# A change to a kernel

A Trainium2 kernel in Tile. Each change is traced through the code before it is run; then its result is given, and at the end why.

## The inputs

From the reference program:

~~~python
D_MODEL = 1024
BATCH = 1
SEQ = 512
DEPTH = 2
CHUNK = 64
Q_BLOCK = 128
N_A_LAYERS = DEPTH // 2
N_B_LAYERS = DEPTH - N_A_LAYERS
A_HEADS = 8
A_HEAD_DIM = D_MODEL // (2 * A_HEADS)
B_HEADS = 16
B_HEAD_DIM = D_MODEL // B_HEADS
LEFT_CHUNKS = 8
BAND_CHUNKS = LEFT_CHUNKS + 1
MAX_REL_DIST = 256
D_FF = -(-8 * D_MODEL // (3 * 256)) * 256
ROPE_THETA = 10000.0
LN_EPS = 1e-5
SUBLN_EPS = 1e-5
DEEPNORM_ALPHA = (2 * DEPTH) ** 0.25
DEEPNORM_BETA = (8 * DEPTH) ** -0.25
DEPTH_2 = 1
D_MIX = D_MODEL
D_A = D_MIX // 2
D_B = D_MIX - D_A
A_HEADS_2 = 4
A_BLOCK = 128
A_HEAD_DIM_2 = D_A // A_HEADS_2
B_HEADS_2 = 4
B_DK = D_B // 2
B_DV = D_B
B_HEAD_K = B_DK // B_HEADS_2
B_HEAD_V = B_DV // B_HEADS_2
B_GATE_RANK = 16
B_GATE_TAU = 16.0
D_FF_2 = 4 * D_MODEL
D_IN = 2 * D_A + 2 * B_DK + 2 * B_DV + B_GATE_RANK
EPS = 1e-6
_drawn_inputs = setup_inputs
def setup_inputs(seed=0):
    out = dict(first_inputs(seed))
    for name, value in second_inputs(seed + 1).items():
        if name != "x":
            out[name + "_2"] = value
    return out
def setup_inputs(seed=0):
    import zlib
    import numpy as np
    out = dict(_drawn_inputs(seed))
    spreads = {}
    factors = {'a_subln_g': 6.804,
     'b_rel_bias': 5.287,
     'gmlp_ln_g_2': 10.06,
     'gmlp_ln_b_2': 24.146,
     'gla_out_g_2': 2.927,
     'gmlp_bs_2': 3.905,
     'gmlp_out_g_2': 3.164}
    for name, (base, spread) in spreads.items():
        noise = np.random.default_rng([zlib.crc32(name.encode()), seed]).standard_normal(out[name].shape)
        drawn = base * np.exp(spread * noise) if base else spread * noise
        out[name] = __import__('jax').numpy.asarray(drawn.astype(out[name].dtype))
    for name, factor in factors.items():
        out[name] = (out[name] * factor).astype(out[name].dtype)
    return out
~~~

## The kernel

This version passes the check below. Parts that the changes do not touch are left out, as marked.

~~~python
import math
from contextlib import ExitStack
import numpy as np
import concourse.bass as bass
import concourse.tile as tile
from concourse import mybir
from concourse._compat import with_exitstack
F32 = mybir.dt.float32
F32R = mybir.dt.float32r
# ... lines 10 to 16 stand in the diff
KT = D // 128
FF, FF2 = 2816, 4096
ALPHA = 4 ** 0.25
# ... lines 20 to 25 stand in the diff
    c, s = np.cos(ang).astype(np.float32), np.sin(ang).astype(np.float32)
    return np.concatenate([c, c, c, c]), np.concatenate([-s, s, -s, s])
class Weights:
    def __init__(self, nc, raw, pairs, specs, n_raw, n_pairs):
# ... lines 30 to 74 stand in the diff
def body(ctx, tc, ins, out, stop=None, dbg=None):
    nc = tc.nc
    ts = lambda i: slice(i * 128, (i + 1) * 128)
    def bcast(src, n):
        return bass.AP(tensor=src.tensor, offset=src.offset, ap=[[0, 128], [1, n]])
    def cols(w, r0, nk, c0, n):
        ld = w.shape[-1]
        return bass.AP(tensor=w.tensor, offset=w.offset + r0 * ld + c0, ap=[[ld, 128], [128 * ld, nk], [1, n]])
    specs, at = [], {}
    def spec(key, w, r0, nk, c0, n, pad=None):
        at[key] = len(specs)
        specs.append((cols(w, r0, nk, c0, n), (nk, pad or n), n if pad else None))
    def rows(key, w, n):
# ... lines 88 to 99 stand in the diff
        for f in range(22):
            spec(("fg", l, f), w, 0, 8, 128 * f, 128)
            spec(("fu", l, f), w, 0, 8, FF + 128 * f, 128)
# ... lines 103 to 114 stand in the diff
    for n, c0 in (("zq", 1024), ("zk", 1280)):
        for f in range(2):
            spec((n, f), win, 0, 8, c0 + 128 * f, 128)
    spec("zlr", win, 0, 8, 2560, 16, 128)
# ... lines 119 to 123 left out
    for f in range(32):
        spec(("f1", f), ins["w_ff1_2"], 0, 8, 128 * f, 128)
    rows("f2", ins["w_ff2_2"], 32)
    const = ctx.enter_context(tc.tile_pool(name="const", bufs=1))
    raw = ctx.enter_context(tc.tile_pool(name="raw", bufs=3))
# ... lines 129 to 141 stand in the diff
                            channel_multiplier=1)
    ones = const.tile([128, 1], F32, name="ones")
    nc.vector.memset(ones, 1.0)
    mhalf = const.tile([128, 8], F32, name="mhalf")
    nc.vector.memset(mhalf, -0.5)
    gb = const.tile([128, 2, D], F32, name="gb")
    def rsqrt(r, v, scale, eps):
        n = v.shape[-1]
        u = small.tile([128, 8], F32, name="rs_in")
        nc.vector.tensor_scalar(u[:, :n], v, scale, eps, op0=OP.mult, op1=OP.add)
        nc.gpsimd.tensor_tensor(r, u[:, :n], mhalf[:, :n], op=OP.pow)
    def passes(ps, lhs, rhs, first, last, lsel, rsel):
        for n, (a, b) in enumerate(((0, 0), (0, 1), (1, 0))):
            nc.tensor.matmul(ps, lhs[a][lsel], rhs[b][rsel], start=first and n == 0, stop=last and n == 2)
# ... lines 156 to 164 stand in the diff
            p = bank(4, 128)
            for k in range(4):
                nc.tensor.transpose(p[:, k, :], y[:, ts(4 * c + k)], ident)
            hi, lo = (w[:, 4 * c:4 * c + 4, ts(t)] for w in (xh, xl))
# ... lines 169 to 195 stand in the diff
            self.key, self.order, self.operand = key, list(order), operand
            self.banks, self.act = {}, {}
        def __call__(self, k, t):
            if t not in self.banks:
                self.banks[t] = [bank(), bank()]
            if k not in self.act:
                self.act[k] = self.operand(k)
            w = W.get(at[self.key, k])
            act = self.act[k]
            first, last = k == self.order[0], k == self.order[-1]
            for n, (a, b) in enumerate(((0, 0), (0, 1), (1, 0))):
                for c in range(2):
                    nc.tensor.matmul(self.banks[t][c], act[a][:, ts(t)], w[b][:, 0, c * 512:(c + 1) * 512],
# ... lines 209 to 216 stand in the diff
        for t in range(NT):
            for n, k in enumerate(o.order[-tail:]):
                o(k, t)
                if t == NT - 1:
                    o.done(k)
# ... lines 222 to 227 stand in the diff
            for k in range(KT):
                passes(p[:, a:b], w, (xh, xl), k == 0, k == KT - 1, (slice(None), k), (slice(None), k, slice(a, b)))
        early = [bank() for _ in keys[:lead]]
# ... lines 231 to 316 stand in the diff
                                         accum_out=st[:, 2 + m:3 + m])
                nc.vector.reciprocal(st[:, 4:6], st[:, 2:4])
                nc.vector.tensor_tensor(st[:, 6:7], st[:, 5:6], lam[:, 3:4], op=OP.mult)
                nc.scalar.activation(e[:, 1, :n], e[:, 1, :n], AF.Copy, scale=st[:, 6:7])
# ... lines 321 to 323 left out
            def transposes(h, i):
# ... lines 325 to 328 left out
                hi, lo = (a[:, 0:i + 1, ts(i)] for a in aT)
                nc.scalar.activation(hi, p[:, :i + 1], AF.Copy)
                nc.vector.tensor_tensor(lo, p[:, :i + 1], hi.bitcast(F32), op=OP.subtract)
            o_, ss = {}, {}
            def values_product(h):
                p = bank()
                for j in range(NT):
                    q0 = min(128 * j, 256)
                    passes(p[:, q0:], V[h // 2], aT, j == 0, j == NT - 1,
# ... lines 338 to 344 stand in the diff
            def norm_sums(h):
                p = bank()
                for i in range(NT):
                    nc.tensor.matmul(p[:, i:i + 1], o_[h][1][:, ts(i)], ones, start=True, stop=True)
                r = small.tile([128, 4], F32, name="a_r")
# ... lines 350 to 377 stand in the diff
            lo = pool.tile([128, S], F32R, name="sl")
            nc.scalar.activation(hi, src[:, k], AF.Copy)
# ... lines 380 to 388 stand in the diff
                f = n // 2
                if n % 2 == 0:
                    gate[f] = sp.tile([128, S], F32, name="gate")
                    nc.scalar.activation(gate[f], p, AF.Silu)
                else:
                    nc.vector.tensor_tensor(h[:, f], p, gate.pop(f), op=OP.mult)
# ... lines 395 to 402 stand in the diff
            ext = persist.tile([16, 640], F32, name="ext")
            tab = ins["b_rel_bias"]
            nc.gpsimd.dma_start(ext[:, 255:640], bass.AP(tensor=tab.tensor, offset=tab.offset, ap=[[513, 16], [1, 385]]))
            nc.vector.tensor_copy(ext[:, 0:255], ext[:, 255:256].to_broadcast([16, 255]))
# ... lines 407 to 416 stand in the diff
                                                        ap=[[0, 128], [1, 640]]))
                nc.gpsimd.dma_start(t, bass.AP(tensor=copies.tensor, offset=copies.offset + 128 * 640 * hd + 127,
# ... lines 419 to 459 stand in the diff
                nc.vector.tensor_tensor_reduce(e[:, :n], p[:, :n], bias[hd][:, S - n:], 1.0, NEG, OP.add, OP.max,
                                               st[:, 0:1])
                nc.vector.tensor_scalar(st[:, 1:2], st[:, 0:1], -1.0, None, op0=OP.mult)
                nc.scalar.activation(e[:, :n], e[:, :n], AF.Exp, bias=st[:, 1:2], accum_out=st[:, 2:3])
                nc.vector.reciprocal(st[:, 3:4], st[:, 2:3])
                nc.scalar.activation(e[:, :n], e[:, :n], AF.Copy, scale=st[:, 3:4])
                soft[hd, i] = e
            def transposes(hd, i):
                e = soft.pop((hd, i))
# ... lines 469 to 475 stand in the diff
                j, m = hd // 2, hd % 2
# ... lines 477 to 507 stand in the diff
        rsqrt(st[:, 1:2], st[:, 0:1], 1.0 / D, eps)
        nc.vector.scalar_tensor_tensor(dst, src, st[:, 1:2], g, op0=OP.mult, op1=OP.mult)
    def add_rms(t, banks, g, m):
        st = small.tile([128, 4], F32, name="ar_st")
# ... lines 512 to 515 left out
        for c in range(2):
            sl = slice(c * 512, (c + 1) * 512)
            nc.vector.scalar_tensor_tensor(m[:, sl], banks[c], st[:, 3:4], g[:, sl], op0=OP.mult, op1=OP.mult)
            nc.vector.tensor_tensor(x[t][:, sl], x[t][:, sl], m[:, sl], op=OP.add)
    def mixers(mb, tails):
        wt = es2.enter_context(tc.tile_pool(name="m_const", bufs=1))
        load = lambda t, src, n: nc.gpsimd.dma_start(t, bcast(src, n))
        glng, glnb, goutg, boutg = (wt.tile([128, 512], F32, name=n) for n in ("glng", "glnb", "goutg", "boutg"))
        bs = wt.tile([128, 4], F32, name="bs")
        wT = tuple(wt.tile([128, 4, 128], F32R, name=f"wT{q}") for q in "hl")
# ... lines 526 to 529 left out
        nc.gpsimd.dma_start(gbias, bass.AP(tensor=ins["gla_gate_b_2"].tensor, offset=ins["gla_gate_b_2"].offset,
                                           ap=[[1, 128], [128, 2]]))
# ... lines 532 to 534 left out
        gw2 = g_es.enter_context(tc.tile_pool(name="gla_w", bufs=2))
# ... lines 536 to 552 left out
        nc.gpsimd.dma_start(bs, bass.AP(tensor=ins["gmlp_bs_2"].tensor, offset=ins["gmlp_bs_2"].offset,
                                        ap=[[1, 128], [128, 4]]))
# ... lines 555 to 562 left out
        def gates():
# ... lines 564 to 566 left out
            A, B, C, E, F = (tp.tile([128, 2, S], F32, name=f"gt{n}") for n in "ABCEF")
# ... lines 568 to 624 left out
        bt = {}
        def outputs(t):
            b = gw2.tile([128, 2, 2, 128], F32, name="bt")
# ... lines 628 to 646 left out
        def mix_transposed(t, src, dst, k0):
            p = bank(4, 128)
            for k in range(4):
                nc.tensor.transpose(p[:, k], src[:, ts(k)], ident)
            hi, lo = (w[:, k0:k0 + 4, ts(t)] for w in dst)
            nc.scalar.activation(hi, p, AF.Copy)
            nc.vector.tensor_tensor(lo, p, hi.bitcast(F32), op=OP.subtract)
# ... lines 654 to 670 left out
        M = {}
        def open_gmlp():
            g_es.close()
            mp = es2.enter_context(tc.tile_pool(name="gmlp", bufs=1))
            M["w"] = es2.enter_context(tc.tile_pool(name="gmlp_w", bufs=2))
# ... lines 676 to 688 left out
        def evac_v(t, p):
# ... lines 690 to 698 left out
            hi, lo = (w[:, t] for w in M["v"])
# ... lines 700 to 706 left out
        def evac_u(t, p):
# ... lines 708 to 710 left out
            st = small.tile([128, 2], F32, name="gu_st")
            nc.scalar.activation(u, a, AF.Square, accum_out=st[:, 0:1])
            rsqrt(st[:, 1:2], st[:, 0:1], 1.0 / 512, EPS_2)
            nc.vector.scalar_tensor_tensor(a, a, st[:, 1:2], goutg, op0=OP.mult, op1=OP.mult)
            gm[t] = a
# ... lines 716 to 729 stand in the diff
            later(13 + h // 2, spatial, h)
        run_slots()
        def operand(k):
# ... lines 733 to 737 left out
        atr(0)
        atr(1)
        for k in o.order[:4]:
# ... lines 741 to 792 stand in the diff
    load_gb(ins["post_mix_g_2"], ins["pre_ff_g_2"])
    def finish_mix(t, banks):
        ys[t] = yp2.tile([128, D], F32, name="y")
# ... lines 796 to 802 stand in the diff
    hs = es3.enter_context(tc.tile_pool(name="hs2", bufs=5))
    h = hp.tile([128, 32, S], F32, name="h2")
# ... lines 805 to 816 stand in the diff
        "w_ff1_2", "w_ff2_2", "post_ff_g_2"]
def kernel(**inputs):
    import concourse.bacc as _bacc
# ... lines 820 to 824 left out
    ins = {n: nc.dram_tensor("in_" + n, a.shape, mybir.dt.from_np(a.dtype), kind="ExternalInput").ap()
# ... lines 826 to 831 left out
~~~

## The check

Each version is built for the chip and then run in the instruction-level simulator with its race detector on. The run must end, and the outputs must be finite and agree with the reference within bounds. A version can fail by a data race, a semaphore race, a deadlock, NaN or inf, wrong values, a read of memory that it has not written, or a refusal by the build. The simulator fills memory that was never written with NaN and refuses most reads of bytes that still belong to an earlier tile. Tile gives a tile its slot at its first write; tiles of one tag take their slots in the order in which the code first writes them, while other ready work may be reordered; a deadlock over slots is found when the kernel is built.

## Change 1, to the kernel above

~~~diff
--- before.py
+++ after.py
@@ -10,7 +10,7 @@
 AF = mybir.ActivationFunctionType
 OP = mybir.AluOpType
 AX = mybir.AxisListType
-PE = mybir.EngineType.PE
+PE, SP = mybir.EngineType.PE, mybir.EngineType.SP
 PSUM = bass.MemoryType.PSUM
 S, D = 512, 1024
 NT = S // 128
@@ -20,6 +20,9 @@
 LAMBDA_INIT = 0.8 - 0.6 * math.exp(-0.3 * 0)
 NEG = float(np.finfo(np.float32).min)
 EPS_LN, EPS_2 = 1e-5, 1e-6
+A_ORDER = (0, 8, 1, 2, 3, 9, 4, 5, 10, 6, 7, 11)
+B_ORDER = A_ORDER
+A_RATE, B_RATE = 3.7, 2.15
 def _rope():
     inv = np.float32(10000.0) ** (-np.arange(0, 64, 2, dtype=np.float32) / np.float32(64))
     ang = inv[:, None].astype(np.float32) * np.arange(S, dtype=np.float32)[None, :]
@@ -30,45 +33,51 @@
         self.nc, self.raw, self.pairs, self.specs = nc, raw, pairs, specs
         self.n_raw, self.n_pairs = n_raw, n_pairs
         self.loaded, self.split, self.released = 0, 0, 0
-        self.r, self.p = {}, {}
-    def _load(self):
+        self.r, self.p, self.extra = {}, {}, set()
+    def load(self):
         i = self.loaded
-        if i >= len(self.specs):
-            return
-        src, (a, b), memset = self.specs[i]
+        src, (a, b), n = self.specs[i]
         t = self.raw.tile([128, 1024], F32, name="wraw")
         v = t[:, :a * b].rearrange("p (a b) -> p a b", a=a)
-        if memset is not None:
+        if n is not None:
             self.nc.gpsimd.memset(t[:, :a * b], 0.0)
-            v = v[:, :, :memset]
+            v = v[:, :, :n]
         self.nc.sync.dma_start(v, src)
         self.r[i] = t
         self.loaded += 1
-    def _split(self):
+    def _split(self, pool, steps=1):
         i = self.split
-        if i >= len(self.specs):
-            return
+        while self.loaded <= i:
+            self.load()
         _, (a, b), _ = self.specs[i]
-        n = a * b
         t = self.r.pop(i)
-        hi = self.pairs.tile([128, 1024], F32R, name="whi")
-        lo = self.pairs.tile([128, 1024], F32R, name="wlo")
-        self.nc.scalar.activation(hi[:, :n], t[:, :n], AF.Copy)
-        self.nc.vector.tensor_tensor(lo[:, :n], t[:, :n], hi[:, :n].bitcast(F32), op=OP.subtract)
-        self.p[i] = tuple(w[:, :n].rearrange("p (a b) -> p a b", a=a) for w in (hi, lo))
+        hi = pool.tile([128, 1024], F32R, name="whi")
+        lo = pool.tile([128, 1024], F32R, name="wlo")
+        n = a * b // steps
+        for s in range(steps):
+            sl = slice(s * n, (s + 1) * n)
+            self.nc.scalar.activation(hi[:, sl], t[:, sl], AF.Copy)
+            self.nc.vector.tensor_tensor(lo[:, sl], t[:, sl], hi[:, sl].bitcast(F32), op=OP.subtract)
+        self.p[i] = tuple(w[:, :a * b].rearrange("p (a b) -> p a b", a=a) for w in (hi, lo))
         self.split += 1
-    def fill(self):
-        while self.split < min(self.released + self.n_pairs, len(self.specs)):
-            while self.loaded <= self.split:
-                self._load()
-            self._split()
-        while self.loaded < min(self.split + self.n_raw, len(self.specs)):
-            self._load()
+    def ahead(self, pool, n):
+        for _ in range(n):
+            self.extra.add(self.split)
+            self._split(pool)
+    def fill(self, steps=0):
+        end = len(self.specs)
+        if steps:
+            return self._split(self.pairs, steps)
+        while self.split < min(self.released + self.n_pairs + len(self.extra), end):
+            self._split(self.pairs)
+        while self.loaded < min(self.split + self.n_raw, end):
+            self.load()
     def get(self, i):
         return self.p[i]
     def done(self, i):
         del self.p[i]
         assert i == self.released, (i, self.released)
+        self.extra.discard(i)
         self.released += 1
         self.fill()
 @with_exitstack
@@ -88,12 +97,13 @@
         for k in range(n):
             spec((key, k), w, 128 * k, 1, 0, D)
     wqkv = ins["a_w_qkv"]
-    for h in range(8):
-        spec(("aq", h), wqkv, 0, 8, 128 * h, 128)
-        spec(("ak", h), wqkv, 0, 8, 1024 + 128 * h, 128)
-        if h % 2 == 0:
+    for n in A_ORDER:
+        if n < 8:
+            spec(("aq", n), wqkv, 0, 8, 128 * n, 128)
+            spec(("ak", n), wqkv, 0, 8, 1024 + 128 * n, 128)
+        else:
             for s in range(2):
-                spec(("av", h // 2, s), wqkv, 512 * s, 4, 2048 + 128 * h, 256)
+                spec(("av", n - 8, s), wqkv, 512 * s, 4, 2048 + 256 * (n - 8), 256)
     rows("awo", ins["a_w_o"], 8)
     def ffn_specs(l):
         w = ins["ffn_w_in"][l]
@@ -103,12 +113,13 @@
         rows(("fo", l), ins["ffn_w_out"][l], 22)
     ffn_specs(0)
     wkv, wq = ins["kv_w"], ins["b_w_q"]
-    for j in range(8):
-        spec(("bq", j), wq, 0, 8, 128 * j, 128)
-        spec(("bk", j), wkv, 0, 8, 128 * j, 128)
-        if j % 2 == 0:
+    for n in B_ORDER:
+        if n < 8:
+            spec(("bq", n), wq, 0, 8, 128 * n, 128)
+            spec(("bk", n), wkv, 0, 8, 128 * n, 128)
+        else:
             for s in range(2):
-                spec(("bv", j // 2, s), wkv, 512 * s, 4, 1024 + 128 * j, 256)
+                spec(("bv", n - 8, s), wkv, 512 * s, 4, 1024 + 256 * (n - 8), 256)
     rows("bwo", ins["b_w_o"], 8)
     ffn_specs(1)
     win = ins["w_in_2"]
@@ -129,13 +140,19 @@
     pairs = ctx.enter_context(tc.tile_pool(name="pairs", bufs=5))
     small = ctx.enter_context(tc.tile_pool(name="small", bufs=4))
     psum = ctx.enter_context(tc.tile_pool(name="psum", bufs=8, space=PSUM))
-    ctx.enter_context(tc.manual_schedule(engines={PE}))
+    ctx.enter_context(tc.manual_schedule(engines={PE, SP}))
     x = [const.tile([128, D], F32, name=f"x{t}") for t in range(NT)]
     xh = const.tile([128, KT, S], F32R, name="xh")
     xl = const.tile([128, KT, S], F32R, name="xl")
-    for t in range(NT):
+    W = Weights(nc, raw, pairs, specs, 3, 5)
+    def load_x(t):
         nc.sync.dma_start(x[t], ins["x"][0, ts(t), :])
-    W = Weights(nc, raw, pairs, specs, 3, 5)
+    load_x(0)
+    load_x(1)
+    W.load()
+    W.load()
+    load_x(2)
+    load_x(3)
     ident = const.tile([128, 128], F32, name="ident")
     nc.gpsimd.memset(ident, 1.0)
     nc.gpsimd.affine_select(ident, ident, pattern=[[-1, 128]], compare_op=OP.is_equal, fill=0.0, base=0,
@@ -156,9 +173,9 @@
     def bank(*shape):
         return psum.tile([128, *(shape or (512,))], F32, name="ps")
     def load_gb(g, b=None):
-        nc.gpsimd.dma_start(gb[:, 0], bcast(g, D))
+        nc.sync.dma_start(gb[:, 0], bcast(g, D))
         if b is not None:
-            nc.gpsimd.dma_start(gb[:, 1], bcast(b, D))
+            nc.sync.dma_start(gb[:, 1], bcast(b, D))
     def transposed(t, y=None):
         y = x[t] if y is None else y
         for c in range(2):
@@ -169,27 +186,44 @@
             nc.scalar.activation(hi, p, AF.Copy)
             nc.vector.tensor_tensor(lo, p, hi.bitcast(F32), op=OP.subtract)
     def layer_norm(t, banks):
-        st = small.tile([128, 2, 6], F32, name="ln_st")
-        mv = small.tile([128, 2], F32, name="ln_mv")
-        r = small.tile([128, 1], F32, name="ln_r")
+        st = small.tile([128, 8], F32, name="ln_st")
         for c in range(2):
             y = x[t][:, c * 512:(c + 1) * 512]
-            nc.vector.scalar_tensor_tensor(y, y, ALPHA, banks[c], op0=OP.mult, op1=OP.add)
-            nc.vector.bn_stats(st[:, c], y)
-        nc.vector.bn_aggr(mv, st.rearrange("p a b -> p (a b)"))
-        rsqrt(r, mv[:, 1:2], 1.0, EPS_LN)
+            nc.vector.scalar_tensor_tensor(y, y, ALPHA, banks[c], op0=OP.mult, op1=OP.add, accum_out=st[:, c:c + 1])
+        nc.vector.tensor_scalar(st[:, 2:3], st[:, 0:1], st[:, 1:2], -1.0 / D, op0=OP.add, op1=OP.mult)
+        for c in range(2):
+            y = x[t][:, c * 512:(c + 1) * 512]
+            nc.scalar.activation(banks[c], y, AF.Square, bias=st[:, 2:3], accum_out=st[:, 3 + c:4 + c])
         for c in range(2):
             sl = slice(c * 512, (c + 1) * 512)
             y = x[t][:, sl]
-            nc.vector.scalar_tensor_tensor(y, y, mv[:, 0:1], gb[:, 0, sl], op0=OP.subtract, op1=OP.mult)
-            nc.vector.scalar_tensor_tensor(y, y, r, gb[:, 1, sl], op0=OP.mult, op1=OP.add)
+            nc.vector.scalar_tensor_tensor(y, y, st[:, 2:3], gb[:, 0, sl], op0=OP.add, op1=OP.mult)
+        nc.vector.tensor_scalar(st[:, 5:6], st[:, 3:4], st[:, 4:5], 1.0 / D, op0=OP.add, op1=OP.mult)
+        rsqrt(st[:, 6:7], st[:, 5:6], 1.0, EPS_LN)
+        for c in range(2):
+            sl = slice(c * 512, (c + 1) * 512)
+            y = x[t][:, sl]
+            nc.vector.scalar_tensor_tensor(y, y, st[:, 6:7], gb[:, 1, sl], op0=OP.mult, op1=OP.add)
     todo = {}
     def later(slot, f, *a):
         todo.setdefault(slot, []).append((f, a))
-    def run_slots():
-        for slot in sorted(todo):
-            for f, a in todo[slot]:
-                f(*a)
+    def run_slots(stream=(), quota=None):
+        stream, spent = list(stream), 0.0
+        for slot in range(max(todo) + 1):
+            units = []
+            while stream and spent < quota(slot):
+                cost, f = stream.pop(0)
+                spent += cost
+                units.append(f)
+            parts = todo.get(slot, [])
+            for n in range(max(len(parts), len(units))):
+                if n < len(parts):
+                    f, a = parts[n]
+                    f(*a)
+                if n < len(units):
+                    units[n]()
+        for _, f in stream:
+            f()
         todo.clear()
     class Out:
         def __init__(self, key, order, operand):
@@ -209,8 +243,11 @@
                                      start=first and n == 0, stop=last and n == 2)
         def done(self, k):
             W.done(at[self.key, k])
-    def out_phase(o, finish, after, tail=4, skip=0):
-        for k in o.order[skip:-tail]:
+    def out_phase(o, finish, after, tail, extra):
+        head = o.order[:-tail]
+        for n, k in enumerate(head):
+            if extra and n == len(head) - W.n_pairs:
+                W.ahead(*extra)
             for t in range(NT):
                 o(k, t)
             o.done(k)
@@ -222,6 +259,22 @@
                 if t >= 2 and n == tail // 2 - 1:
                     after(t - 2)
             finish(t, o.banks[t])
+    def out_last(o, finish, after, early):
+        for t in range(3):
+            for n, k in enumerate(o.order[4:]):
+                o(k, t)
+                if t == 2 and n == 1:
+                    after(0)
+            finish(t, o.banks[t])
+        ks = o.order if early == 3 else o.order[4:]
+        for n, k in enumerate(ks):
+            o(k, 3)
+            o.done(k)
+            if n == (2 if early == 3 else 1):
+                after(1)
+            if n == 6:
+                after(2)
+        finish(3, o.banks[3])
     def in_tiles(keys, evac, lead=0, tails=()):
         def run(key, p, a, b):
             w = W.get(at[key])
@@ -231,86 +284,106 @@
         for n, key in enumerate(keys[:lead]):
             run(key, early[n], 0, 256)
             if n < len(tails):
-                tails[n]()
-        for f in tails[lead:]:
-            f()
+                for f in tails[n]:
+                    f()
         for n, key in enumerate(keys):
             p = early[n] if n < lead else bank()
             run(key, p, 256 if n < lead else 0, 512)
             W.done(at[key])
             evac(n, p)
-    for t in range(NT):
-        transposed(t)
-    W.fill()
-    def attention_a(oT):
+    def part_project(key, state, part):
+        if part == 0:
+            state[key] = bank()
+        p, w = state[key], W.get(at[key])
+        for k in range(2 * part, 2 * part + 2):
+            passes(p, w, (xh, xl), k == 0, k == KT - 1, (slice(None), k), (slice(None), k))
+        if part == 3:
+            W.done(at[key])
+            return state.pop(key)
+    def part_values(name, g, t, s, p):
+        w = W.get(at[name, g, s])
+        for k in range(4 * s, 4 * s + 4):
+            passes(p, (xh, xl), w, k == 0, k == KT - 1, (slice(None), k, ts(t)), (slice(None), k % 4))
+        if t == NT - 1:
+            W.done(at[name, g, s])
+    def projections(order, project, values):
+        stream = []
+        for n in order[1:]:
+            if n < 8:
+                stream += [(1.3, lambda n=n, w=w, c=c: project(n, w, c)) for w in range(2) for c in range(4)]
+            else:
+                stream += [(1.3, lambda g=n - 8, t=t, c=c: values(g, t, c)) for t in range(NT) for c in range(2)]
+        return stream
+    def attention_a(oT, wo):
         with ExitStack() as es:
             pool = lambda name, bufs, **kw: es.enter_context(tc.tile_pool(name=name, bufs=bufs, **kw))
             persist, work = pool("a_const", 1), pool("a_work", 2)
             cs = persist.tile([128, 2, S], F32, name="cs")
-            nc.gpsimd.dma_start(cs[:, 0], ins["rope_cos"])
-            nc.gpsimd.dma_start(cs[:, 1], ins["rope_sin"])
             lp = persist.tile([128, 4, 64], F32, name="lp")
-            nc.gpsimd.dma_start(lp.rearrange("p a b -> p (a b)"), bcast(ins["a_lambda"], 256))
             gcol = persist.tile([128, 1], F32, name="gcol")
-            nc.gpsimd.dma_start(gcol, bass.AP(tensor=ins["a_subln_g"].tensor, offset=ins["a_subln_g"].offset,
-                                              ap=[[1, 128], [1, 1]]))
-            nc.vector.tensor_scalar(gcol, gcol, 1.0 - LAMBDA_INIT, None, op0=OP.mult)
+            aT = tuple(persist.tile([128, 4, S], F32R, name=f"aT{q}") for q in "hl")
             lam = persist.tile([128, 4], F32, name="lam")
-            for m in range(2):
-                nc.vector.tensor_tensor(lp[:, 2 * m], lp[:, 2 * m], lp[:, 2 * m + 1], op=OP.mult)
-                nc.vector.tensor_reduce(lam[:, m:m + 1], lp[:, 2 * m], axis=AX.X, op=OP.add)
-            nc.scalar.activation(lam[:, 0:2], lam[:, 0:2], AF.Exp)
-            nc.vector.tensor_tensor(lam[:, 2:3], lam[:, 0:1], lam[:, 1:2], op=OP.subtract)
-            nc.vector.tensor_scalar(lam[:, 3:4], lam[:, 2:3], LAMBDA_INIT, None, op0=OP.add)
-            aT = tuple(persist.tile([128, 4, S], F32R, name=f"aT{q}") for q in "hl")
-            for a in aT:
-                nc.vector.memset(a[:, 3, 256:384].bitcast(F32), 0.0)
-            qk, V = {}, {}
-            def project(h, which):
-                p = bank()
-                w = W.get(at["aq" if which == 0 else "ak", h])
-                for k in range(KT):
-                    passes(p, w, (xh, xl), k == 0, k == KT - 1, (slice(None), k), (slice(None), k))
-                W.done(at["aq" if which == 0 else "ak", h])
-                q = work.tile([128, S], F32, name="rq")
+            def load_constants():
+                nc.sync.dma_start(cs[:, 0], ins["rope_cos"])
+                nc.sync.dma_start(cs[:, 1], ins["rope_sin"])
+                nc.sync.dma_start(lp.rearrange("p a b -> p (a b)"), bcast(ins["a_lambda"], 256))
+                nc.sync.dma_start(gcol, bass.AP(tensor=ins["a_subln_g"].tensor, offset=ins["a_subln_g"].offset,
+                                                ap=[[1, 128], [1, 1]]))
+            def constants():
+                nc.vector.tensor_scalar(gcol, gcol, 1.0 - LAMBDA_INIT, None, op0=OP.mult)
+                for m in range(2):
+                    nc.vector.tensor_tensor(lp[:, 2 * m], lp[:, 2 * m], lp[:, 2 * m + 1], op=OP.mult)
+                    nc.vector.tensor_reduce(lam[:, m:m + 1], lp[:, 2 * m], axis=AX.X, op=OP.add)
+                nc.scalar.activation(lam[:, 0:2], lam[:, 0:2], AF.Exp)
+                nc.vector.tensor_tensor(lam[:, 2:3], lam[:, 0:1], lam[:, 1:2], op=OP.subtract)
+                nc.vector.tensor_scalar(lam[:, 3:4], lam[:, 2:3], LAMBDA_INIT, None, op0=OP.add)
+                for a in aT:
+                    nc.vector.memset(a[:, 3, 256:384].bitcast(F32), 0.0)
+            qk, V, state = {}, {}, {}
+            def rope(h, which, p):
+                q, qs = x[3][:, :S], x[3][:, S:]
+                r = work.tile([128, S], F32, name="r")
                 nc.scalar.activation(q, p, AF.Copy)
-                qs = work.tile([128, S], F32, name="rqs")
+                nc.vector.tensor_tensor(r, p, cs[:, 0], op=OP.mult)
                 for g in range(4):
                     nc.scalar.dma_start(qs[32 * g:32 * g + 32], q[32 * (g ^ 1):32 * (g ^ 1) + 32])
-                nc.vector.tensor_tensor(q, q, cs[:, 0], op=OP.mult)
-                nc.vector.tensor_tensor(qs, qs, cs[:, 1], op=OP.mult)
-                nc.vector.tensor_tensor(q, q, qs, op=OP.add)
+                nc.gpsimd.tensor_tensor(qs, qs, cs[:, 1], op=OP.mult)
+                nc.gpsimd.tensor_tensor(r, r, qs, op=OP.add)
                 hi = work.tile([128, S], F32R, name=f"qkh{which}")
                 lo = work.tile([128, S], F32R, name=f"qkl{which}")
                 sc = 0.125 if which == 0 else 1.0
-                nc.scalar.activation(hi, q, AF.Copy, scale=sc)
-                nc.vector.scalar_tensor_tensor(lo, q, sc, hi.bitcast(F32), op0=OP.mult, op1=OP.subtract)
+                nc.scalar.activation(hi, r, AF.Copy, scale=sc)
+                nc.vector.scalar_tensor_tensor(lo, r, sc, hi.bitcast(F32), op0=OP.mult, op1=OP.subtract)
                 qk[h, which] = (hi, lo)
-            def values(g, half):
-                if half == 0:
+            def project(h, which, part):
+                p = part_project(("aq" if which == 0 else "ak", h), state, part)
+                if p is not None:
+                    rope(h, which, p)
+            def values(g, t, c):
+                if t == 0 and c == 0:
                     V[g] = tuple(work.tile([128, NT, 256], F32R, name=f"v{q}") for q in "hl")
-                p = bank(2, 256)
-                for t in range(2):
-                    for k in range(KT):
-                        w = W.get(at["av", g, k // 4])
-                        passes(p[:, t], (xh, xl), w, k == 0, k == KT - 1, (slice(None), k, ts(2 * half + t)),
-                               (slice(None), k % 4))
-                if half == 1:
-                    for s in range(2):
-                        W.done(at["av", g, s])
-                hi, lo = (v[:, 2 * half:2 * half + 2] for v in V[g])
-                nc.scalar.activation(hi, p, AF.Copy)
-                nc.vector.tensor_tensor(lo, p, hi.bitcast(F32), op=OP.subtract)
-            soft, tr = {}, {}
+                if t % 2 == 0 and c == 0:
+                    state["v"] = bank(2, 256)
+                p = state["v"]
+                part_values("av", g, t, c, p[:, t % 2])
+                if t % 2 == 1 and c == 1:
+                    hi, lo = (v[:, t - 1:t + 1] for v in V[g])
+                    nc.scalar.activation(hi, p, AF.Copy)
+                    nc.vector.tensor_tensor(lo, p, hi.bitcast(F32), op=OP.subtract)
+            soft = {}
             def scores(h, i):
                 n = 128 * (i + 1)
                 N = max(256, n)
                 st = small.tile([128, 8], F32, name="a_st")
-                e = work.tile([128, 2, S], F32, name="a_e")
+                e = x[(4 * h + i) % 3].rearrange("p (m k) -> p m k", m=2)
+                ps = [bank(), bank()]
+                for a, b in ((0, 0), (0, 1), (1, 0)):
+                    for m in range(2):
+                        sl = slice(64 * m, 64 * m + 64)
+                        nc.tensor.matmul(ps[m][:, :N], qk[h, 0][a][sl, ts(i)], qk[h, 1][b][sl, :N],
+                                         start=(a, b) == (0, 0), stop=a == 1)
                 for m in range(2):
-                    p = bank()
-                    sl = slice(64 * m, 64 * m + 64)
-                    passes(p[:, :N], qk[h, 0], qk[h, 1], True, True, (sl, ts(i)), (sl, slice(0, N)))
+                    p = ps[m]
                     nc.vector.memset(p[0:64, n - 64:n], NEG)
                     nc.vector.tensor_reduce(st[:, m:m + 1], p[:, :n], axis=AX.X, op=OP.max, negate=True)
                     nc.scalar.activation(e[:, m, :n], p[:, :n], AF.Exp, bias=st[:, m:m + 1],
@@ -338,7 +411,7 @@
                            (slice(None), j, slice(128 * (h % 2), 128 * (h % 2) + 128)),
                            (slice(None), j, slice(q0, S)))
                 o = work.tile([128, S], F32, name="a_o")
-                sq = work.tile([128, S], F32, name="a_sq")
+                sq = work.tile([128, S], F32, name="a_sq", bufs=1)
                 nc.scalar.activation(o, p, AF.Copy)
                 nc.scalar.activation(sq, o, AF.Square)
                 o_[h] = (o, sq)
@@ -350,28 +423,35 @@
                 rsqrt(r, p[:, 0:4], 1.0 / 128, EPS_LN)
                 ss[h] = r
             def norm_apply(h):
-                p = bank()
+                p, o = bank(), o_[h][0]
                 for i in range(NT):
                     nc.tensor.transpose(p[:, ts(i)], ss[h][:, i:i + 1].to_broadcast([128, 128]), ident)
-                nc.vector.scalar_tensor_tensor(oT[:, h], p, gcol, o_[h][0], op0=OP.mult, op1=OP.mult)
-            proj = [[lambda h=h: project(h, 0), lambda h=h: project(h, 1)] +
-                    ([lambda h=h: values(h // 2, 0), lambda h=h: values(h // 2, 1)] if h % 2 == 0 else [])
-                    for h in range(8)]
-            for f in proj[0]:
-                f()
-            for h in range(7):
-                n = len(proj[h + 1])
-                for m, f in enumerate(proj[h + 1]):
-                    later(4 * h + (m if n == 4 else 2 * m), f)
-            for h in range(8):
-                later(4 * h + 6, values_product, h)
+                nc.vector.scalar_tensor_tensor(o, p, gcol, o, op0=OP.mult, op1=OP.mult)
+                hi, lo = (w[:, h] for w in oT)
+                nc.scalar.activation(hi, o, AF.Copy)
+                nc.vector.tensor_tensor(lo, o, hi.bitcast(F32), op=OP.subtract)
+            with tc.manual_schedule():
+                transposed(0)
+                transposed(1)
+                W.fill(4)
+                load_constants()
+                W.fill()
+            in_tiles([("aq", 0), ("ak", 0)], lambda n, p: rope(0, n, p), 2,
+                     [[], [lambda: transposed(2), lambda: transposed(3), constants]])
+            stream = projections(A_ORDER, project, values)
+            stream += [(1.3, lambda k=k, t=t: wo(k, t)) for t in range(3) for k in range(4)]
+            for _ in range(10):
+                stream.pop(0)[1]()
             for h in range(8):
                 for i in range(4):
                     later(4 * h + i, scores, h, i)
+                    if i == 0 and h:
+                        later(4 * h + 2, values_product, h - 1)
                     later(4 * h + i + 2, transposes, h, i)
                 later(4 * h + 7, norm_sums, h)
                 later(4 * h + 8, norm_apply, h)
-            run_slots()
+            later(34, values_product, 7)
+            run_slots(stream, lambda s: A_RATE * (s + 1) + 2.6)
     def splitter(pool, src):
         def operand(k):
             hi = pool.tile([128, S], F32R, name="sh")
@@ -380,9 +460,9 @@
             nc.vector.tensor_tensor(lo, src[:, k], hi.bitcast(F32), op=OP.subtract)
             return hi, lo
         return operand
-    def ffn(l, tails, finish, after):
-        with tc.tile_pool(name="h", bufs=1) as hp, tc.tile_pool(name="hs", bufs=5) as hs, \
-             tc.tile_pool(name="silu", bufs=2) as sp:
+    def ffn(l, tails, finish, after, extra):
+        with tc.tile_pool(name="h", bufs=1) as hp, tc.tile_pool(name="hs", bufs=6) as hs, \
+             tc.tile_pool(name="silu", bufs=2) as sp, tc.tile_pool(name="pairs_f", bufs=extra) as xp:
             h = hp.tile([128, 22, S], F32, name="h")
             gate = {}
             def evac(n, p):
@@ -395,8 +475,8 @@
             keys = [k for f in range(22) for k in (("fg", l, f), ("fu", l, f))]
             in_tiles(keys, evac, 4, tails)
             load_gb(ins["ln_g"][l, 1], ins["ln_b"][l, 1])
-            out_phase(Out(("fo", l), range(22), splitter(hs, h)), finish, after)
-    def attention_b(oT, tails):
+            out_phase(Out(("fo", l), range(22), splitter(hs, h)), finish, after, 6, (xp, extra))
+    def attention_b(oT, wo, tails):
         with ExitStack() as es:
             pool = lambda name, bufs, **kw: es.enter_context(tc.tile_pool(name=name, bufs=bufs, **kw))
             persist, work, dram = pool("b_const", 1), pool("b_work", 2), pool("b_dram", 1, space=bass.MemoryType.DRAM)
@@ -407,10 +487,10 @@
             extd = dram.tile([16, 640], F32, name="extd")
             nc.gpsimd.dma_start(extd, ext)
             copies = dram.tile([16, 128, 640], F32, name="copies")
-            aT = [tuple(persist.tile([128, 4, S], F32R, name=f"aT{n}{q}") for q in "hl") for n in range(2)]
-            for a in (*aT[0], *aT[1]):
+            aT = tuple(persist.tile([128, 4, S], F32R, name=f"aT{q}") for q in "hl")
+            for a in aT:
                 nc.vector.memset(a[:, 3, 256:384].bitcast(F32), 0.0)
-            qk, V, bias, soft = {}, {}, {}, {}
+            qk, V, bias, soft, state, o_ = {}, {}, {}, {}, {}, {}
             def load_bias(hd):
                 t = work.tile([128, S], F32, name="bias", bufs=3)
                 nc.gpsimd.dma_start(copies[hd], bass.AP(tensor=extd.tensor, offset=extd.offset + 640 * hd,
@@ -419,41 +499,36 @@
                                                ap=[[639, 128], [1, S]]))
                 nc.gpsimd.memset(t[0:64, 448:512], NEG)
                 bias[hd] = t
-            def project(j, which, p=None):
-                key = "bq" if which == 0 else "bk", j
-                if p is None:
-                    p = bank()
-                    w = W.get(at[key])
-                    for k in range(KT):
-                        passes(p, w, (xh, xl), k == 0, k == KT - 1, (slice(None), k), (slice(None), k))
-                    W.done(at[key])
+            def split(j, which, p):
                 hi = work.tile([128, S], F32R, name=f"qkh{which}")
                 lo = work.tile([128, S], F32R, name=f"qkl{which}")
                 sc = 0.125 if which == 0 else 1.0
                 nc.scalar.activation(hi, p, AF.Copy, scale=sc)
                 nc.vector.scalar_tensor_tensor(lo, p, sc, hi.bitcast(F32), op0=OP.mult, op1=OP.subtract)
                 qk[j, which] = (hi, lo)
-            def values(g, half):
-                if half == 0:
-                    V[g] = tuple(work.tile([128, NT, 256], F32R, name=f"v{q}") for q in "hl")
-                p = bank(2, 256)
-                for t in range(2):
-                    for k in range(KT):
-                        w = W.get(at["bv", g, k // 4])
-                        passes(p[:, t], (xh, xl), w, k == 0, k == KT - 1, (slice(None), k, ts(2 * half + t)),
-                               (slice(None), k % 4))
-                if half == 1:
-                    for s in range(2):
-                        W.done(at["bv", g, s])
-                hi, lo = (v[:, 2 * half:2 * half + 2] for v in V[g])
-                nc.scalar.activation(hi, p, AF.Copy)
-                nc.vector.tensor_tensor(lo, p, hi.bitcast(F32), op=OP.subtract)
+            def project(j, which, part):
+                p = part_project(("bq" if which == 0 else "bk", j), state, part)
+                if p is not None:
+                    split(j, which, p)
+            def values(g, t, c):
+                if t == 0 and c == 0:
+                    V[g] = work.tile([128, NT, 4, 2, 64], F32R, name="v")
+                if t % 2 == 0 and c == 0:
+                    state["v"] = bank(2, 256)
+                p = state["v"]
+                part_values("bv", g, t, c, p[:, t % 2])
+                if t % 2 == 1 and c == 1:
+                    for tt in range(2):
+                        hi, lo = (V[g][:, t - 1 + tt, :, q] for q in range(2))
+                        pv = p[:, tt].rearrange("p (h e) -> p h e", h=4)
+                        nc.scalar.activation(hi, pv, AF.Copy)
+                        nc.vector.tensor_tensor(lo, pv, hi.bitcast(F32), op=OP.subtract)
             def scores(hd, i):
                 j, m = hd // 2, hd % 2
                 n = 128 * (i + 1)
                 N = max(256, n)
                 st = small.tile([128, 4], F32, name="b_st")
-                e = work.tile([128, S], F32, name="b_e", bufs=4)
+                e = work.tile([128, S], F32, name="b_e", bufs=3)
                 p = bank()
                 sl = slice(64 * m, 64 * m + 64)
                 passes(p[:, :N], qk[j, 0], qk[j, 1], True, True, (sl, ts(i)), (sl, slice(0, N)))
@@ -469,7 +544,7 @@
                 p = bank(4, 128)
                 for j in range(i + 1):
                     nc.tensor.transpose(p[:, j], e[:, ts(j)], ident)
-                hi, lo = (a[:, 0:i + 1, ts(i)] for a in aT[hd % 2])
+                hi, lo = (a[:, 0:i + 1, ts(i)] for a in aT)
                 nc.scalar.activation(hi, p[:, :i + 1], AF.Copy)
                 nc.vector.tensor_tensor(lo, p[:, :i + 1], hi.bitcast(F32), op=OP.subtract)
             def values_product(hd):
@@ -477,31 +552,37 @@
                 p = bank()
                 for kt in range(NT):
                     q0 = min(128 * kt, 256)
-                    passes(p[:, q0:], V[j // 2], aT[m], kt == 0, kt == NT - 1,
-                           (slice(None), kt, slice(128 * (j % 2), 128 * (j % 2) + 128)),
-                           (slice(None), kt, slice(q0, S)))
-                sl = slice(64 * m, 64 * m + 64)
-                nc.scalar.activation(oT[sl, j], p[sl], AF.Copy)
+                    v = V[hd // 4][:, kt, hd % 4].rearrange("p q e -> p (q e)")
+                    for q in range(2):
+                        nc.tensor.matmul(p[:, q0:], v, aT[q][:, kt, q0:], start=kt == 0 and q == 0,
+                                         stop=kt == NT - 1 and q == 1)
+                if m == 0:
+                    o_[j] = work.tile([128, S], F32, name="b_o", bufs=1)
+                o, mine, other = o_[j], slice(64 * m, 64 * m + 64), slice(64 - 64 * m, 128 - 64 * m)
+                nc.scalar.activation(o[mine], p[other], AF.Copy)
+                nc.vector.tensor_tensor(o[mine], p[mine], o[mine], op=OP.add)
+                if m == 1:
+                    hi, lo = (w[:, j] for w in oT)
+                    nc.scalar.activation(hi, o, AF.Copy)
+                    nc.vector.tensor_tensor(lo, o, hi.bitcast(F32), op=OP.subtract)
             for hd in range(3):
                 load_bias(hd)
-            in_tiles([("bq", 0), ("bk", 0)], lambda n, p: project(0, n, p), 2,
-                     [*tails[:-1], lambda: values(0, 0), tails[-1]])
-            values(0, 1)
-            for j in range(7):
-                later(8 * j + 0, project, j + 1, 0)
-                later(8 * j + 2, project, j + 1, 1)
-                if j % 2 == 1:
-                    later(8 * j + 4, values, (j + 1) // 2, 0)
-                    later(8 * j + 6, values, (j + 1) // 2, 1)
-            for hd in range(16):
-                later(4 * hd + 6, values_product, hd)
-                if hd + 3 < 16:
-                    later(4 * hd + 4, load_bias, hd + 3)
+            stream = projections(B_ORDER, project, values)
+            stream += [(1.3, lambda k=k, t=t: wo(k, t)) for t in range(3) for k in range(4)]
+            first = [stream.pop(0)[1] for _ in range(4)]
+            in_tiles([("bq", 0), ("bk", 0)], lambda n, p: split(0, n, p), 2, [tails[0], [*first, *tails[-1]]])
+            for _ in range(4):
+                stream.pop(0)[1]()
             for hd in range(16):
                 for i in range(4):
                     later(4 * hd + i, scores, hd, i)
+                    if i == 0 and hd:
+                        later(4 * hd + 2, values_product, hd - 1)
                     later(4 * hd + i + 2, transposes, hd, i)
-            run_slots()
+                if hd + 3 < 16:
+                    later(4 * hd + 4, load_bias, hd + 3)
+            later(66, values_product, 15)
+            run_slots(stream, lambda s: B_RATE * (s + 1) + 2.6)
     def rms(dst, src, g, eps):
         st = small.tile([128, 2], F32, name="rm_st")
         nc.scalar.activation(dst, src, AF.Square, accum_out=st[:, 0:1])
@@ -716,14 +797,15 @@
         for g, (n, ev) in enumerate((("zvb", evac_vb), ("zg", evac_g), ("zv", evac_v), ("zu", evac_u))):
             for s in range(4):
                 later(4 * g + s, group, n, s, ev)
-                if n == "zvb":
-                    later(4 * g + s, scores, s)
-        later(2, keys, 0)
+        later(3, keys, 0)
         later(3, keys, 1)
         for t in range(NT):
-            later(4 + t, updates, t)
-            later(7 + t, outputs, t)
-            later(9 + t - (t == 3), lambda t=t: mix_transposed(t, bt[t].rearrange("p a b c -> p (a b c)"), mb, 0))
+            later(3 + t // 2, scores, t)
+            later(4 + t // 2, updates, t)
+        tr = lambda t: mix_transposed(t, bt[t].rearrange("p a b c -> p (a b c)"), mb, 0)
+        for slot, f, t in ((8, outputs, 0), (8, outputs, 1), (9, tr, 0), (9, outputs, 2), (10, tr, 1), (10, outputs, 3),
+                           (11, tr, 2), (11, tr, 3)):
+            later(slot, f, t)
         todo[11] = [e for e in todo[11] if e[0] is not group] + [(open_gmlp, ())] + [e for e in todo[11] if e[0] is group]
         later(12, spatial_weights)
         for h in range(4):
@@ -741,52 +823,55 @@
             o(k, 1)
         atr(2)
         atr(3)
-        for k in o.order[:4]:
-            o(k, 2)
-        for k in o.order[:4]:
-            o(k, 3)
-            o.done(k)
+        for t in (2, 3):
+            for k in o.order[:4]:
+                o(k, t)
+                if t == 3:
+                    o.done(k)
         return o
     def dump():
         for t in range(NT):
             nc.sync.dma_start(out[0, ts(t), :], x[t])
-    late = lambda: [lambda: transposed(2), lambda: None, lambda: transposed(3)]
-    with tc.tile_pool(name="oT", bufs=1) as op:
-        oT = op.tile([128, 8, S], F32, name="oT")
-        attention_a(oT)
-        load_gb(ins["ln_g"][0, 0], ins["ln_b"][0, 0])
-        with tc.tile_pool(name="a_s", bufs=5) as sp:
-            out_phase(Out("awo", range(8), splitter(sp, oT)), layer_norm, transposed)
+    def mixer_layer(l, attention, key, *a):
+        with tc.tile_pool(name="oT", bufs=1) as op:
+            oT = tuple(op.tile([128, 8, S], F32R, name=f"oT{q}") for q in "hl")
+            o = Out(key, range(8), lambda k: tuple(w[:, k] for w in oT))
+            attention(oT, o, *a)
+            load_gb(ins["ln_g"][l, 0], ins["ln_b"][l, 0])
+            if l == 0:
+                for t in range(NT):
+                    load_x(t)
+            with tc.tile_pool(name="pairs_o", bufs=3) as xp:
+                W.ahead(xp, 3)
+                out_last(o, layer_norm, transposed, 3)
+    T = transposed
+    last = [[], [], [lambda: T(3)]]
+    mixer_layer(0, attention_a, "awo")
     if stop == "a":
         return dump()
-    ffn(0, late(), layer_norm, transposed)
+    ffn(0, last, layer_norm, T, 2)
     if stop == "f0":
         return dump()
-    with tc.tile_pool(name="oT", bufs=1) as op:
-        oT = op.tile([128, 8, S], F32, name="oT")
-        attention_b(oT, late())
-        load_gb(ins["ln_g"][1, 0], ins["ln_b"][1, 0])
-        with tc.tile_pool(name="b_s", bufs=5) as sp:
-            out_phase(Out("bwo", range(8), splitter(sp, oT)), layer_norm, transposed)
+    mixer_layer(1, attention_b, "bwo", [[lambda: T(2)], [lambda: T(3)]])
     if stop == "b":
         return dump()
     ys, y2 = {}, {}
     es2 = ctx.enter_context(ExitStack())
     yp = es2.enter_context(tc.tile_pool(name="y", bufs=2))
     g3 = es2.enter_context(tc.tile_pool(name="g3", bufs=1)).tile([128, D], F32, name="g3")
-    mb = tuple(es2.enter_context(tc.tile_pool(name="mb" + q, bufs=1)).tile([128, 4, S], F32R, name="mb" + q)
-               for q in "hl")
     def finish_f1(t, banks):
         layer_norm(t, banks)
         ys[t] = yp.tile([128, D], F32, name="y")
         rms(ys[t], x[t], g3, EPS_2)
     if stop == "f1":
-        ffn(1, late(), layer_norm, transposed)
+        ffn(1, last, layer_norm, T, 1)
         return dump()
-    nc.gpsimd.dma_start(g3, bcast(ins["pre_mix_g_2"], D))
+    nc.sync.dma_start(g3, bcast(ins["pre_mix_g_2"], D))
     after_f1 = lambda t: transposed(t, ys[t])
-    ffn(1, late(), finish_f1, after_f1)
-    wo2 = mixers(mb, [lambda: after_f1(2), lambda: None, lambda: after_f1(3)])
+    ffn(1, last, finish_f1, after_f1, 1)
+    mb = tuple(es2.enter_context(tc.tile_pool(name="mb" + q, bufs=1)).tile([128, 4, S], F32R, name="mb" + q)
+               for q in "hl")
+    wo2 = mixers(mb, [[lambda: after_f1(2)], [], [lambda: after_f1(3)]])
     es2.close()
     es3 = ctx.enter_context(ExitStack())
     yp2 = es3.enter_context(tc.tile_pool(name="y2", bufs=2))
@@ -796,7 +881,7 @@
         add_rms(t, banks, gb[:, 0], ys[t])
         rms(ys[t], x[t], gb[:, 1], EPS_2)
     after_mix = lambda t: transposed(t, ys[t])
-    out_phase(wo2, finish_mix, after_mix, tail=4, skip=4)
+    out_last(wo2, finish_mix, after_mix, 4)
     if stop == "mix":
         return dump()
     hp = es3.enter_context(tc.tile_pool(name="h2", bufs=1))
@@ -805,12 +890,12 @@
     def evac_f1(n, p):
         nc.scalar.activation(h[:, n], p, AF.Relu)
         nc.vector.tensor_tensor(h[:, n], h[:, n], h[:, n], op=OP.mult)
-    in_tiles([("f1", f) for f in range(32)], evac_f1, 4, [lambda: after_mix(2), lambda: None, lambda: after_mix(3)])
-    nc.gpsimd.dma_start(gb[:, 0], bcast(ins["post_ff_g_2"], D))
+    in_tiles([("f1", f) for f in range(32)], evac_f1, 4, [[lambda: after_mix(2)], [], [lambda: after_mix(3)]])
+    nc.sync.dma_start(gb[:, 0], bcast(ins["post_ff_g_2"], D))
     def finish_ff(t, banks):
         add_rms(t, banks, gb[:, 0], yp2.tile([128, D], F32, name="y"))
         nc.scalar.dma_start(out[0, ts(t), :], x[t])
-    out_phase(Out("f2", range(32), splitter(hs, h)), finish_ff, lambda t: None)
+    out_phase(Out("f2", range(32), splitter(hs, h)), finish_ff, lambda t: None, 4, None)
 _INS = ["x", "a_w_qkv", "a_lambda", "a_subln_g", "a_w_o", "kv_w", "b_w_q", "b_rel_bias", "b_w_o", "ln_g", "ln_b",
         "ffn_w_in", "ffn_w_out", "pre_mix_g_2", "w_in_2", "gmlp_ln_g_2", "gmlp_ln_b_2", "gmlp_ws_2", "gmlp_bs_2",
         "gmlp_out_g_2", "gla_gate_w_2", "gla_gate_b_2", "gla_out_g_2", "w_out_2", "post_mix_g_2", "pre_ff_g_2",
~~~

### Trace

1. Hunks in order.
- `PE, SP` go under `manual_schedule`; `A_ORDER`, `B_ORDER` and the rates are added.
- `Weights` gains `ahead`, `extra` and `fill(steps)`; tags `wraw` (3), `whi`/`wlo` (5).
- Specs for `aq/ak/av` and `bq/bk/bv` follow the new order.
- x loads interleave with two `W.load()`; `load_gb` moves to `nc.sync`.
- `layer_norm` takes sums through `accum_out` and writes Square into `banks[c]`.
- `run_slots` interleaves a stream by quota; `out_phase`, `out_last`, `part_project`, `part_values` and `projections` are new or changed.
- `attention_a`: `x[3]` is rope scratch, `x[0..2]` hold `e`, the two score halves interleave on two banks, `a_sq` has one buffer, `oT` is a hi/lo pair.
- `ffn`: `hs` 6, `pairs_f`, tail 6.
- `attention_b`: one `aT` pair, packed `v`, `b_e` 3, `b_o` 1.
- `mixers` slots move; `mixer_layer` reloads x; tails become lists.

2. Weight order in layer A. Specs: aq0=0, ak0=1, av00=2, av01=3, aq1=4, ak1=5. `W.fill(4)` splits spec 0, and `W.fill()` splits up to 5. The stream runs `values(0,t,c)` and calls `done` at t=3, c=0 then c=1, giving 2, 3. After that the stream follows `order[1:]`, so `assert i == self.released` holds in spec order.

3. PSUM in layer A. The stream has 8·3+8+8·2+8+8·2+8 entries after the first eight: 88 in all, plus 12 `wo` units. Ten are popped first, so 78 projection units remain. Units emitted through slot s number ceil((3.7(s+1)+2.6)/1.3): 79 at s=26, so the `wo` units start at slot 26 and reach 90 at s=30 (117.3/1.3). They read `oT` heads 0..3, which `norm_apply(3)` has written by slot 20. `wo(k,0)` is unit 79, t=1 starts at unit 83 (slot 28: 109.9/1.3 gives 85), and t=2 at unit 87 (slot 29: 88). From slot 29 six banks stay live until `layer_norm`. Two banks remain. `scores(7,1..3)` needs two at once, and both are freed by DVE and ACT readers alone. From slot 29 each other `bank()` is written by PE and freed by non-PE readers traced in the same call. The tag has 8 slots from a free pool, so the work serialises without a cycle unless such a reader itself waits on a later PE instruction.

4. Is a projection ready before its scores? The `a1` parts: two are popped early and six remain, emitted by slot 1 (10/1.3 gives 8). Head 2 is units 7–14, done by slot 4 (17). Head 3 is units 15–22, done by slot 6 (22). The tag `qkh0` has 2 buffers. q3 completes at unit 18, slot 5 (24.8/1.3 gives 20), and needs the slot of q1, which `scores(1,3)` reads at slot 7. `rope` writes hi on ACT, which lies outside the manual set {PE, SP}, so that write can be deferred. The projection bank p is freed by the q copy and by `r = p*cos`. `r` has 2 buffers: q3 holds one and k3 (unit 22, slot 6) holds the other, each until its hi and lo are written. Units 23–30 are `values(1)` in the second `v` buffer. q4 completes at unit 34, slot 10 (34), after head 1 ended at slot 7. No PE instruction ahead of `scores(1,3)` depends on the deferred writes.

5. Later heads. q4's hi needs q2's slot, freed by `scores(2,3)` at slot 11, and k4 completes at unit 38, slot 12 (39). q5 completes at unit 42, slot 13 (42), and needs q3's slot, freed at slot 15. k5 completes at unit 46, slot 15 (48). `values(2)` covers units 47–54 and first writes `v` at unit 50, slot 16 (51). It needs V[0], last read by `values_product(1)` at slot 10, which is free. q6 completes at unit 58, slot 19 (59), after head 4's last score is traced in that slot. q7 completes at unit 66, slot 22 (68), and k7 at unit 70, slot 23. `values(3)` writes at unit 74, slot 24 (74), after `values_product(3)` at slot 18, and finishes by slot 26, in time for `values_product(6)` at slot 30. The deferred writes never exceed the two `r` buffers.

6. `x` as scratch. `e = x[(4h+i)%3]` is written at slot s and read by `transposes` at s+2. The next writer comes at s+3. `transposed(2)` and `transposed(3)` are traced in the tails, before the first `rope`. `mixer_layer` reloads with `load_x(t)` before `out_last` at l=0. Attention B does not use x as scratch. One `aT`: at slot 4h+2 the list order is `scores(h,0)`'s registration, then `values_product(h-1)`, then `transposes(h,0)`. The product reads `aT` before the overwrite, and `transposes(h-1,3)` came at slot 4h+1.

7. Row tiles in `scores`. The halves m=0 and m=1 use rows 0–63 and 64–127 and write `ps[0]` and `ps[1]`. The Trainium skill, PSUM — Partial Sum Buffer, forbids different row tiles writing one bank at the same time; these are two live tiles in separate banks.

8. `out_last` with early=3. For t=0..2 it reads awo4..7 while awo0..3 are unreleased, so eight pairs are live: 5 plus `W.ahead(xp, 3)`. During the loop over t=3, `done(0)` fills up to released+5+3=9 from `pairs`, taking the slot just released. After awo5 leaves `extra`, the bound stays at 13: 6+5+2, 7+5+1, 8+5+0. The live `pairs` tiles are then 8..12, five. `after(0,1,2)` all run, and `last` supplies `T(3)` at n=2. With early=4, `mixers` has already released four keys, and n==6 never occurs, but the `f1` tails supply 2 and 3.

9. `ffn` with tail 6. The head has 16 keys, and `ahead` runs at n=11, when 11..15 are live, adding 16 (and 17). The tail needs 16..21, six pairs: with extra=1 that is 5+1. `hs` needs six operands and has 6 buffers. Whether operand slots free on last read rests on Tile's release, which follows all accessors, so `act[15]` frees after the head.

10. Layer norm. sum/D negated goes to `st[:,2]`. Square of (y−mean) writes `banks[c]` in fp32 after DVE has read it, then y is overwritten, which is a tracked WAR. A question remains: does `scalar_tensor_tensor` accept `accum_out`, and does it reduce with add? With op1=add a sum follows either way; the Trainium skill does not say whether the builder accepts it.

11. Attention B product. `v` is [128, hi|lo] with M=128, so partitions 0–63 hold hi·a and 64–127 hold lo·a. ACT copies `p[other]` to `o[mine]`, a shift of 64 partitions, and DVE adds `p[mine]`, with one PSUM input and the same start partition. The sum is complete for both m. B's rate is 1.65 units per slot against 8 slots per pair. q1,k1 finish at unit 8, slot 3, and q3 at unit 20, slot 10, before `scores(3,3)` at slot 15. `split` reads PSUM directly, so q3 and k3 (unit 24, slot 12) hold banks until slot 15. `state["v"]` (unit 25, slot 13) holds one more, which leaves five banks for scores. The spec order for q4 is unit 33 onward, slot 18. The `wo` units 81–92 fall in slots 47–53. From slot 52 six banks are held and two serve the rest. `oT[0..3]` was written by slot 34.

12. Space. `oT` doubles to 32 KiB, but `a_e`, `rq`, `rqs`, one `aT` pair and the splitter pools go, and `mb` moves later. The total cannot be formed, since lines are left out.

13. Weighing. No certain fault was traced. The open risks are space, a slot cycle under manual SP order, and the `accum_out` form. The riskiest new access is x used as scratch, closed by `load_x(t)` under `if l == 0`. The version is expected to pass.

Verdict before the run: it passes the check (chance of passing: 66 in 100).

### Result

The version passed the check.

## Why change 1 passed

A near version deadlocked:

~~~text
DeadlockException: Deadlock detected!
Tile bt_11348 (needed by I-11357, InstActivation from kernel.py::721) is waiting for a slot of tag 'bt' (without tag= or offset=, a tile's tag is its name) of pool 'gla_w' (bufs=2); all of that tag's slots are held by bt_11262, bt_11288.
Tile ps_11438 (needed by I-11439, InstMatmult from kernel.py::731) is waiting for a slot of tag 'ps' (without tag= or offset=, a tile's tag is its name) of pool 'psum' (bufs=8); all of that tag's slots are held by ps_11228, ps_11229, ps_11230, ps_11231, ps_11350, ps_11364, ps_11380, ps_11394.
[cut]
~~~

From that version to this one:

~~~diff
--- before.py
+++ after.py
@@ -803,6 +803,8 @@
             later(3 + t // 2, scores, t)
             later(4 + t // 2, updates, t)
-            later(8 + t // 2, outputs, t)
-            later(10 + t // 2, lambda t=t: mix_transposed(t, bt[t].rearrange("p a b c -> p (a b c)"), mb, 0))
+        tr = lambda t: mix_transposed(t, bt[t].rearrange("p a b c -> p (a b c)"), mb, 0)
+        for slot, f, t in ((8, outputs, 0), (8, outputs, 1), (9, tr, 0), (9, outputs, 2), (10, tr, 1), (10, outputs, 3),
+                           (11, tr, 2), (11, tr, 3)):
+            later(slot, f, t)
         todo[11] = [e for e in todo[11] if e[0] is not group] + [(open_gmlp, ())] + [e for e in todo[11] if e[0] is group]
         later(12, spatial_weights)
~~~

The most fragile place is the new order in `mixers`, where tag `bt` has two slots (`gla_w`, `bufs=2`) and `PE` is under `manual_schedule`. The deciding rule comes from the code and the message: a `bt` slot returns only after `mix_transposed` has read the tile on PE, so the `bt` write of a third `outputs` call waits for an earlier `tr`, and that `tr` must still get its `ps` slot while the waiting `outputs` calls hold theirs.

The near version put `outputs` at `8 + t // 2` (slots 8, 8, 9, 9) and the transposes at `10 + t // 2` (slots 10, 10, 11, 11). All four `outputs` came before any reader. The message shows bt_11348 waiting while bt_11262 and bt_11288 hold both slots, likely t=2 behind t=0 and t=1. The eight `ps` slots then filled, and I-11439 on PE waited for one, at line 731, which by the diff's offset of 81 lines is `nc.tensor.transpose(p[:, k], src[:, ts(k)], ident)` in `mix_transposed`, the reader that would free `bt`. Tile found this while building.

This version places `(9, tr, 0)` before `(9, outputs, 2)` and `(10, tr, 1)` before `(10, outputs, 3)`, so at most two `bt` tiles are live. The original kernel was protected the same way: `outputs` at `7 + t`, `tr` for t=0 at slot 9 and registered ahead of `outputs` for t=2.

On a chip. No chip run of this version is shown, and a pass in the simulator leaves that open.

The trace in hindsight. The trace reached the pass without its tightest cause: step 1 lists "`mixers` slots move", and no later step counts `bt` against `bufs=2`. Steps 2–9 closed other real risks.

Step 3: "88 in all" holds; the printed sum gives 80 after the first eight, and seven head groups and four value groups of 8 give 88. Step 4: "`a1` parts: two are popped early" holds. Step 5 is false where it puts q6 "after head 4's last score is traced in that slot": slot 19 lists `norm_sums(3)`, `transposes(4,1)`, `scores(4,3)`, and unit 58 runs after the first of these, so q6's hi is one more deferred write. Step 6 names `scores(h,0)` with slot 4h+2, but that call is in slot 4h; slot 4h+2 lists `values_product(h-1)`, `transposes(h,0)`, `scores(h,2)`, so its conclusion stands. Step 12 rested on left-out lines; step 10 on a guess about `accum_out`. The result settles space, `accum_out` and the SP order for build and simulator.

To carry over. When calls are moved between slots under a manual PE order, count the live tiles of each tag against `bufs`, and check that the PE reader freeing a slot is issued before the writer that needs it, or that neither this reader nor any PE instruction ahead of it waits, for data or for a slot such as a `ps` bank, on that deferred write.
